# A change to a kernel

A Trainium2 kernel in raw Bass. Each change is traced through the code before it is run; then its result is given, and at the end why.

## The inputs

From the reference program:

~~~python
D_MODEL = 1024
BATCH = 1
SEQ = 512
DEPTH = 2
HEAD_DIM = 64
N_HEADS_A = 8
N_HEADS_B = 8
WIDTH_A = N_HEADS_A * HEAD_DIM
WIDTH_B = N_HEADS_B * HEAD_DIM
DILATED_CONFIGS = ((128, 1), (512, 4), (2048, 16))
SEG = 128
Q_BLOCK = 128
RET_HEADS = 4
RET_QK_DIM = D_MODEL // RET_HEADS
RET_V_DIM = 2 * D_MODEL // RET_HEADS
RET_CHUNK = 128
MLP_HIDDEN = 4 * D_MODEL
RMS_EPS = 1e-6
GN_EPS = 1e-6
EVEN_IN = 3 * WIDTH_A + 3 * WIDTH_B + N_HEADS_B
ODD_IN = 6 * D_MODEL
N_EVEN = (DEPTH + 1) // 2
N_ODD = DEPTH // 2
kernel_name = "hybrid_dilated_fox_retention_trunk"
_drawn_inputs = setup_inputs
def setup_inputs(seed: int = 0) -> dict:
    key = jax.random.key(seed)
    ks = jax.random.split(key, 12)
    f32 = jnp.float32
    out_scale = (2.0 * DEPTH) ** -0.5
    def dense(k, shape, fan_in, scale=1.0):
        return jax.random.normal(k, shape, f32) * (scale * fan_in ** -0.5)
    return {
        "x": jax.random.normal(ks[0], (BATCH, SEQ, D_MODEL), f32),
        "norm_mix_g": 1.0 + 0.02 * jax.random.normal(ks[1], (DEPTH, D_MODEL), f32),
        "norm_ffn_g": 1.0 + 0.02 * jax.random.normal(ks[2], (DEPTH, D_MODEL), f32),
        "even_w_in": dense(ks[3], (N_EVEN, D_MODEL, EVEN_IN), D_MODEL),
        "even_b_f": 2.0 + 0.5 * jax.random.normal(ks[4], (N_EVEN, N_HEADS_B), f32),
        "even_w_out": dense(ks[5], (N_EVEN, WIDTH_A + WIDTH_B, D_MODEL), WIDTH_A + WIDTH_B, out_scale),
        "odd_w_in": dense(ks[6], (N_ODD, D_MODEL, ODD_IN), D_MODEL),
        "odd_w_out": dense(ks[7], (N_ODD, 2 * D_MODEL, D_MODEL), 2 * D_MODEL, out_scale),
        "ffn_w_in": dense(ks[8], (DEPTH, D_MODEL, MLP_HIDDEN), D_MODEL),
        "ffn_w_out": dense(ks[9], (DEPTH, MLP_HIDDEN, D_MODEL), MLP_HIDDEN, out_scale),
        "final_g": 1.0 + 0.02 * jax.random.normal(ks[10], (D_MODEL,), f32),
    }
def setup_inputs(seed=0):
    import zlib
    import numpy as np
    out = dict(_drawn_inputs(seed))
    spreads = {}
    factors = {'norm_mix_g': 3.677, 'norm_ffn_g': 3.289, 'final_g': 2.927}
    for name, (base, spread) in spreads.items():
        noise = np.random.default_rng([zlib.crc32(name.encode()), seed]).standard_normal(out[name].shape)
        drawn = base * np.exp(spread * noise) if base else spread * noise
        out[name] = jnp.asarray(drawn.astype(out[name].dtype))
    for name, factor in factors.items():
        out[name] = (out[name] * factor).astype(out[name].dtype)
    return out
~~~

## The kernel

This version passes the check below. Parts that the changes do not touch are left out, as marked.

~~~python
from contextlib import ExitStack
import numpy as np
import concourse.bass as bass
from concourse import mybir
F32 = mybir.dt.float32
F32R = mybir.dt.float32r
BF16 = mybir.dt.bfloat16
ALU = mybir.AluOpType
ACT = mybir.ActivationFunctionType
P = 128
S = 512
D = 1024
TT = S // P
KT = D // P
HD = 64
WA = 512
NHEAD = 16
NFOX = 8
RH = 4
HID = 4096
CHUNKS = HID // D
EPS = 1e-6
PASSES = ((0, 0), (0, 1), (1, 0))
NEG = -1e30
BIG = 3.0e38
PAN_M0 = 8
PAN_O = PAN_M0 + 4 * CHUNKS
PAN_M1 = PAN_O + 4 * RH
JOB_M0 = 4 * PAN_M0 + 1
JOB_O = JOB_M0 + 16 * CHUNKS
JOB_M1 = JOB_O + 20 * RH
AEV_M0 = 24
AEV_O = AEV_M0 + 8 * CHUNKS
AEV_M1 = AEV_O + 12 * RH
LEV_O = 16
DEV_M0 = 9
DEV_O = DEV_M0 + 8 * CHUNKS
DEV_M1 = DEV_O + 8 * RH
DEV_END = DEV_M1 + 8 * CHUNKS
E_PANELS = [("v", 0), ("qk", 0), ("qk", 1), ("qk", 2), ("v", 1), ("qk", 3), ("out", 0), ("out", 1)]
GATE_JOB = 4
GATE_COLS = 32 + NFOX
def first_bank(jobs, q):
    return 2 + q if q < 2 else (jobs + q) % 2
def e_bank(j):
    return j if j < 4 else j % 2
def e_first_job(n):
    return 4 * n + (1 if n >= 1 else 0)
def e_job_of(pair, which):
    panel = {0: 1, 1: 2, 2: 3, 3: 5}[pair // 2]
    return e_first_job(panel) + 2 * (pair % 2) + which
def e_lev(job):
    return e_aev(job) - (4 if job < e_first_job(4) else 8)
def e_aev(job):
    return job + 1 if job < GATE_JOB else job
STEPS = {7: [(0, None, None, None)],
# ... lines 57 to 72 left out
TAIL = [(None, 15, 14, 6), (None, None, 15, None), (None, None, None, 7)]
EARLY_KT = 6
WARM_UP = 15
PT_BY_SCALAR = (False, False, True)
UNITS = ((3,), (2,), (1, 0))
ORDER = (3, 2, 1, 0)
OFF = {3: 0, 2: 512, 1: 896, 0: 1152}
def pt_count(h, u):
    mine = [v for v in range(3) if PT_BY_SCALAR[v] == PT_BY_SCALAR[u]]
    return PT_BY_SCALAR[u], len(mine) * h + mine.index(u) + 1
def out_bank(j):
    return {27: 2, 28: 3}.get(j, j % 2)
def out_order(at, q):
    return (q % 2, q // 2) if isinstance(at, int) else (q // 4, q % 4)
def trunk(nc, x_in, norm_mix_g, norm_ffn_g, even_w_in, even_b_f, even_w_out, odd_w_in, odd_w_out,
# ... lines 88 to 96 left out
    with ExitStack() as ctx:
        def sb(name, shape, dt=F32):
            return ctx.enter_context(nc.sbuf_tensor(name, shape, dt))
        def sem(name):
            return ctx.enter_context(nc.semaphore(name))
        slots = [[sb(f"w_{part}{s}", [P, 8, 512], F32R) for part in ("hi", "lo")] for s in range(2)]
        raw = sb("raw", [P, 4, 2, 512])
        x_at = nc.sbuf_base
        x = sb("x", [P, TT, D])
        hT = [sb(f"hT_{part}", [P, KT, S], F32R) for part in ("hi", "lo")]
        gain = sb("gain", [P, D])
# ... lines 108 to 110 left out
        arena_r = sb("arena_r", [P, 16, S], F32R)
        x_q = nc.alloc_sbuf_tensor_at("x_q", [P, TT * D], F32R, offset=x_at)
        arena_q = nc.alloc_sbuf_tensor_at("arena_q", [P, 10752], F32R, offset=arena_at)
        arena_f = nc.alloc_sbuf_tensor_at("arena_f", [P, KT * NFOX], F32, offset=arena_r_at)
        ident = sb("ident", [P, P])
        ident_bf = sb("ident_bf", [P, P], BF16)
        causal_bf = sb("causal_bf", [P, P], BF16)
        bias_f = sb("bias_f", [NFOX, 1])
        negmax = sb("negmax", [P, 2, 4])
        den = sb("den", [P, 2, 8])
        rden = sb("rden", [P, 8])
        ssum = sb("ssum", [P, 4])
        var = sb("var", [P, 4])
        rstd = sb("rstd", [P, 4])
        half_neg = sb("half_neg", [P, 1])
        gn_stats = sb("gn_stats", [P, 4, 6])
        gn_mv = sb("gn_mv", [P, 4, 2])
        gn_var = sb("gn_var", [P, 4])
        gn_rstd = sb("gn_rstd", [P, 4])
        wf = arena_f[:, :].rearrange("p (k n) -> p k n", k=KT)
        wf_stack = arena_q[:, 4096 - GATE_COLS * KT:4096].rearrange("p (k n) -> p k n", k=KT)
        v_sb = x[:, 0:2, :].rearrange("p a (b n) -> p (a b) n", b=2)
        q_stack = arena_q[:, 0:2048].rearrange("p (s h n) -> p s h n", s=2, h=2)
        k_stack = arena_q[:, 2048:4096].rearrange("p (s h n) -> p s h n", s=2, h=2)
        k_lo = x_q[:, 2 * D:3 * D].rearrange("p (s n) -> p s n", s=2)
        ROWS = (slice(0, HD), slice(HD, P))
        prob = arena[:, 4096:6656].rearrange("p (s n) -> p s n", s=2)
        probT = arena[:, 6656:7936]
        table = arena[:, 7936:8960].rearrange("p (s n) -> p s n", s=2)
        delta = arena[:, 8960:9472]
        lncount = arena[:, 9472:9984]
        o_sb = arena[:, 9984:10496]
        gate = arena[0:NFOX, 4096:6144].rearrange("p (s n) -> p s n", s=4)
        negc = o_sb[0:NFOX, :]
        causal = table[:, 0, 0:P]
        zeros = arena[:, 10496:10752].bitcast(BF16)
        xn = arena[:, 4096:6144].rearrange("p (s n) -> p s n", s=2)
        junk = arena[:, 6656:7680]
        relu_sb = arena[:, 0:1024].rearrange("p (s n) -> p s n", s=2)
        sq_sb = arena[:, 1024:2048].rearrange("p (s n) -> p s n", s=2)
        rq_parts = arena_q[:, 0:4096].rearrange("p (a w k n) -> p a w k n", a=2, w=2, k=2)
        att_parts = arena_q[:, 4096:6656].rearrange("p (a n) -> p a n", a=2)
        att_tmp = gain[:, :].rearrange("p (s n) -> p s n", s=2)
        y_sb = arena[:, 6656:8704].rearrange("p (t n) -> p t n", t=TT)
        decay = arena[:, 8704:10752].rearrange("p (h n) -> p h n", h=RH)
        rv_parts = [arena_r[:, 8:12, :], arena_r[:, 12:16, :]]
        ATT_OFF = (0, 512, 896, 1152)
        oT = [arena_r[:, 0:8, :], arena_r[:, 8:16, :]]
        hid = oT
        yT = [arena_r[:, 0:4, :], arena_r[:, 4:8, :]]
        bank = [ctx.enter_context(nc.psum_tensor(f"bank{i}", [P, 512], F32)) for i in range(8)]
        raw_landed = [sem(f"raw_landed{c}") for c in range(4)]
        hi_split = sem("hi_split")
        lo_split = sem("lo_split")
        job_done = sem("job_done")
        aev = sem("aev")
        lev = sem("lev")
        dev = sem("dev")
        x_landed = [sem(f"x_landed{t}") for t in range(TT)]
        ident_landed = sem("ident_landed")
        const_landed = sem("const_landed")
        wf_landed = sem("wf_landed")
        gain_landed = sem("gain_landed")
        decay_landed = sem("decay_landed")
        consts_made = sem("consts_made")
        half_made = sem("half_made")
        half_square = sem("half_square")
        sum_joined = sem("sum_joined")
        zeros_made = sem("zeros_made")
        wf_hi = sem("wf_hi")
        wf_lo = sem("wf_lo")
        ss_ready = sem("ss_ready")
        var_ready = sem("var_ready")
        rstd_ready = sem("rstd_ready")
        xn_ready = sem("xn_ready")
        xnT_done = sem("xnT_done")
        hT_hi = sem("hT_hi")
        hT_lo = sem("hT_lo")
        gate_low = sem("gate_low")
        gate_abs = sem("gate_abs")
        gate_min = sem("gate_min")
        gate_exp = sem("gate_exp")
        gate_ln = sem("gate_ln")
        negc_ready = sem("negc_ready")
        negc_saved = sem("negc_saved")
        table_tmp = sem("table_tmp")
        table_ready = sem("table_ready")
        bias_landed = [sem(f"bias_landed{i}") for i in range(2)]
        score_done = sem("score_done")
        logit_ready = sem("logit_ready")
        prob_ready = sem("prob_ready")
# ... lines 202 to 230 left out
        def _(sp):
            def load_x(t):
                sp.dma_start(x[:, t, :], x_tiles[t]).then_inc(x_landed[t], 16)
            def quarter(n, c, srcs):
                if not (isinstance(n, int) and n == 0):
                    sp.wait_ge(lo_split, 4 * n + c - 3)
                for e, src in enumerate(srcs):
                    dst = raw[:, c, e, :]
                    if len(src.shape) == 3:
                        dst = dst.rearrange("p (w n) -> p w n", w=2)
                    sp.dma_start(dst, src).then_inc(raw_landed[c], 16)
            def plain(w, r0, c0):
                return [w[bass.ds(r0 + P * k, P), bass.ds(c0, 512)] for k in range(KT)]
            def query_key(w, c0, width):
                return [w[P * k:P * k + P, bass.ds(c0, 2 * width)].rearrange("p (w n) -> p w n", w=2)[:, :, 0:256]
                        for k in range(KT)]
            def panel(n, srcs):
                for c in range(4):
                    quarter(n, c, srcs[2 * c:2 * c + 2])
            def e_panel(n):
                kind, i = E_PANELS[n]
                if kind == "v":
                    return plain(w_even, 0, 3 * WA * i + 2 * WA)
                if kind == "qk":
                    return query_key(w_even, 3 * WA * (i // 2) + 256 * (i % 2), WA)
                return plain(w_eout, 0, 512 * i)
            load_x(0)
            sp.dma_start(ident[:, :], c_ident).then_inc(ident_landed, 16)
            first = e_panel(0)
            quarter(0, 0, first[0:2])
            quarter(0, 1, first[2:4])
            load_x(1)
            for c in range(2, 4):
                quarter(0, c, first[2 * c:2 * c + 2])
            load_x(2)
            load_x(3)
            with nc.allow_non_contiguous_dma(reason="eight biases, one a partition"):
                for dst, src in ((causal, c_causal), (delta, c_delta), (lncount, c_lncount),
                                 (bias_f[:, :], even_b_f.rearrange("a f -> f a"))):
                    sp.dma_start(dst, src).then_inc(const_landed, 16)
            sp.dma_start(wf[:, :, :], w_even[:, 6 * WA:6 * WA + NFOX].rearrange("(k p) n -> p k n", p=P)
                         ).then_inc(wf_landed, 16)
            for n in range(1, PAN_M0):
                panel(n, e_panel(n))
            sp.wait_ge(pv_done, NHEAD)
            for t in range(3):
                load_x(t)
            def mlp(layer, base, c):
                w1, w2 = ffn_w_in[layer], ffn_w_out[layer]
                for e in range(2):
                    panel(base + 4 * c + e, plain(w1, 0, 1024 * c + 512 * e))
                for e in range(2):
                    panel(base + 4 * c + 2 + e, plain(w2, 1024 * c, 512 * e))
            with sp.Fori(0, CHUNKS) as c:
                mlp(0, PAN_M0, c)
            def head_qk(h):
                v = w_odd[:, 0:2 * D].rearrange("r (w n) -> r w n", w=2)
                return [v[P * k:P * k + P, :, bass.ds(256 * h, 256)] for k in range(KT)]
            def head_out(h):
                return [w_oout[bass.ds(512 * h + P * c, P), 512 * f:512 * f + 512] for c in range(4) for f in range(2)]
            panel(PAN_O, head_qk(0))
            panel(PAN_O + 1, plain(w_odd, 0, 2 * D))
            panel(PAN_O + 2, plain(w_odd, 0, 4 * D))
            with sp.Fori(1, RH) as h:
                panel(PAN_O - 1 + 4 * h, head_qk(h))
                panel(PAN_O + 4 * h, plain(w_odd, 0, 2 * D + 512 * h))
                panel(PAN_O + 1 + 4 * h, plain(w_odd, 0, 4 * D + 512 * h))
                panel(PAN_O + 2 + 4 * h, head_out(h - 1))
            panel(PAN_O + 15, head_out(RH - 1))
            with sp.Fori(0, CHUNKS) as c:
                mlp(1, PAN_M1, c)
            for t in range(TT - 1):
                sp.wait_ge(xn_ready, 16 + t + 1)
                sp.dma_start(out_tiles[t], xn[:, t % 2, :]).then_inc(out_saved[t % 2], 16)
            for f in range(2):
                half = slice(512 * f, 512 * f + 512)
                sp.wait_ge(xn_ready, 16 + TT + f)
                sp.dma_start(out_tiles[TT - 1][:, half], xn[:, 1, half]).then_inc(out_saved[1], 16)
            sp.wait_ge(out_saved[0], 16 * 2)
            sp.wait_ge(out_saved[1], 16 * 3)
        @block.tensor
        def _(pe):
            def job(parity, stat, mov, slot_waits, kts=KT, first=None):
                for k in range(kts):
                    slot_waits(k)
                    for n, (a, b) in enumerate(PASSES):
                        mm = pe.matmul(bank[parity][:, :] if first is None else bank[parity][0:first, :],
                                       stat(k, a), mov(k, b),
                                       start=(k == 0 and n == 0), stop=(k == kts - 1 and n == 2))
                mm.then_inc(job_done, 1)
            def nowait(k):
                pass
            def quarter_wait(n):
                def w(k):
                    if k % 2 == 0:
                        pe.wait_ge(lo_split, 4 * n + k // 2 + 1)
                return w
            def turn_xn(norm, t):
                pe.wait_ge(xn_ready, 4 * norm + t + 1)
                for b in range(2):
                    if t >= 2:
                        pe.wait_ge(hT_lo, 8 * norm + 2 * (t - 2) + b + 1)
                    dst = bank[4 + 2 * (t % 2) + b]
                    for k in range(4):
                        mm = pe.transpose(dst[:, P * k:P * k + P],
                                          xn[:, t % 2, P * (4 * b + k):P * (4 * b + k) + P], ident[:, :])
                    mm.then_inc(xnT_done, 1)
            def first_panel(norm, n, slot):
                w = slots[slot]
                jobs, devs = {1: (JOB_M0, DEV_M0), 2: (JOB_O, DEV_O), 3: (JOB_M1, DEV_M1)}[norm]
                turn_xn(norm, 2)
                for half in range(2):
                    pe.wait_ge(hT_lo, 8 * norm + 4 * half + 4)
                    for q in range(4):
                        if half == 0 and q == 2:
                            turn_xn(norm, 3)
                            pe.wait_ge(dev, devs)
                        dst = bank[first_bank(jobs, q)]
                        c = 256 * half
                        for k in range(KT):
                            if half == 0 and q == 0 and k % 2 == 0:
                                pe.wait_ge(lo_split, 4 * n + k // 2 + 1)
                            for i, (a, b) in enumerate(PASSES):
                                mm = pe.matmul(dst[:, c:c + 256], w[a][:, k, P * q:P * q + P],
                                               hT[b][:, k, c:c + 256],
                                               start=(k == 0 and i == 0), stop=(k == KT - 1 and i == 2))
                        if half == 1:
                            mm.then_inc(job_done, 1)
            def keep_busy(count):
                for _ in range(count):
                    pe.matmul(bank[3][:, :], zeros[:, 0:P], zeros, start=True, stop=True)
            pe.wait_ge(zeros_made, 1)
            keep_busy(WARM_UP)
            pe.wait_ge(ident_landed, 16)
            def scores_unit(h, u):
                q = 3 * h + u
                ready = ((4 * h - 1), 4 * h, 4 * h + 1)[u]
                if ready > 0:
                    pe.wait_ge(logit_ready, ready)
                if u == 0:
                    pe.wait_ge(lev, e_lev(e_job_of(h // 2, 1)))
                dst = bank[2 + q % 2]
                col = 0
                own, head, st = ROWS[h % 2], h % 2, (h // 2) % 2
                fox = h >= 8
                if h == 8 and u == 0:
                    pe.wait_ge(consts_made, 2)
                for tb in UNITS[u]:
                    n = P * (tb + 1)
                    tokens = slice(P * tb, P * tb + P)
                    pe.matmul(dst[:, col:col + n], q_stack[:, st, head, tokens], k_stack[:, st, head, 0:n],
                              start=True, stop=False)
                    mm = pe.matmul(dst[:, col:col + n], q_stack[own, st, head, tokens], k_lo[own, st, 0:n],
                                   start=False, stop=not fox)
                    if fox:
                        mm = pe.matmul(dst[:, col + n - P:col + n], ident_bf[:, :], causal_bf[:, :],
                                       start=False, stop=True)
                    col += n
                mm.then_inc(score_done, 1)
            def pt_wait(h, u):
                by_scalar, count = pt_count(h, u)
                pe.wait_ge(pt_s if by_scalar else pt_v, count)
            def turn_prob(h, u):
                q = 3 * h + u
                pe.wait_ge(prob_ready, 4 * h + (1, 2, 4)[u])
                if q >= 2:
                    pt_wait((q - 2) // 3, (q - 2) % 3)
                dst = bank[4 + q % 2]
                col = 0
                for tb in UNITS[u]:
                    for s in range(tb + 1):
                        mm = pe.transpose(dst[:, col:col + P], prob[:, h % 2, OFF[tb] + P * s:OFF[tb] + P * s + P],
                                          ident[:, :])
                        col += P
                mm.then_inc(ptT_done, 1)
            def gather_values(h):
                if h % 2 == 0 and h >= 2:
                    pe.wait_ge(o_norm, h // 2)
                pe.wait_ge(aev, e_aev(e_first_job(0 if h < 8 else 4) + 3))
                for u in range(3):
                    pt_wait(h, u)
                    for tb in UNITS[u]:
                        for s in range(tb + 1):
                            c = P * tb + HD * (h % 2)
                            o = OFF[tb] + P * s
                            mm = pe.matmul(bank[6][:, c:c + HD], probT[:, o:o + P],
                                           v_sb[:, s, HD * (h % 8):HD * (h % 8) + HD],
                                           start=(s == 0), stop=(s == tb))
                mm.then_inc(pv_done, 1)
            def turn_output(pair):
                pe.wait_ge(o_norm, pair + 1)
                if pair:
                    pe.wait_ge(oT_lo, pair)
                for t in range(TT):
                    mm = pe.transpose(bank[7][:, P * t:P * t + P], o_sb[:, P * t:P * t + P], ident[:, :])
                mm.then_inc(oT_done, 1)
            def out_part(j, ks):
                n = 6 + (j - e_first_job(6)) // 4
# ... lines 429 to 437 left out
                if ks[-1] == KT - 1:
                    mm.then_inc(job_done, 1)
            def e_job_free(j):
                if j < 2:
                    return
                p = {29: 25, 30: 26}.get(j, j - 2)
                if p == GATE_JOB:
                    pe.wait_ge(dev, 1)
                elif p < 4 or 17 <= p < 21:
                    pe.wait_ge(aev, e_aev(p))
                elif p < 25:
                    pe.wait_ge(lev, e_lev(p))
                else:
                    pe.wait_ge(dev, 1 + p - 24)
            def value_part(q, c):
                pe.wait_ge(lo_split, c + 1)
                pe.wait_ge(hT_lo, 2 * q + 1 + c // 2)
                w = slots[0]
                for k in (2 * c, 2 * c + 1):
                    for i, (a, b) in enumerate(PASSES):
                        mm = pe.matmul(bank[e_bank(q)][:, :], hT[a][:, k, P * q:P * q + P], w[b][:, k, :],
                                       start=(k == 0 and i == 0), stop=(k == KT - 1 and i == 2))
                if c == 3:
                    mm.then_inc(job_done, 1)
            turn_xn(0, 0)
            keep_busy(WARM_UP // 2)
# ... lines 464 to 473 left out
            def project(j, k, stat, mov):
                if k == 0:
                    e_job_free(j)
                for i, (a, b) in enumerate(PASSES):
                    mm = pe.matmul(bank[e_bank(j)][:, :], stat(k, a), mov(k, b), start=(k == 0 and i == 0),
                                   stop=(k == KT - 1 and i == 2))
                if k == KT - 1:
                    mm.then_inc(job_done, 1)
            pe.wait_ge(wf_lo, 1)
            e_job_free(GATE_JOB)
            for k in range(KT):
                mm = pe.matmul(bank[GATE_JOB % 2][0:GATE_COLS, :], wf_stack[:, k, :], hT[0][:, k, :],
                               start=(k == 0), stop=(k == KT - 1))
                if k < KT - 1:
                    for kk in (k, KT - 1) if k == 0 else (k,):
                        pe.matmul(bank[GATE_JOB % 2][0:NFOX, :], wf_stack[:, kk, 0:NFOX], hT[1][:, kk, :],
                                  start=False, stop=False)
            mm.then_inc(job_done, 1)
            def k_tile(j, k):
                n = (j - 1) // 4
# ... lines 494 to 508 left out
            def attention(h, g, v, pair, n):
                u, what = n // 3, n % 3
                if n == 9:
                    if pair is not None:
                        turn_output(pair)
                elif what == 0 and h is not None:
                    scores_unit(h, u)
                elif what == 1 and u == 0 and v is not None:
                    gather_values(v)
                elif what == 2 and g is not None:
                    turn_prob(g, u)
            def beside(steps, jobs_k):
                pieces = 10 * len(steps)
                for i, (j, k) in enumerate(jobs_k):
                    k_tile(j, k)
                    for n in range(i * pieces // len(jobs_k), (i + 1) * pieces // len(jobs_k)):
                        attention(*steps[n // 10], n % 10)
# ... lines 526 to 537 left out
            for j in range(29, 33):
                e_job_free(j)
                out_part(j, range(KT))
                if j in (30, 31):
                    turn_xn(1, j - 30)
            def mlp(c, pan, jobs, avs, dvs, first=None, last=None):
                if first is not None:
                    first_panel(first, pan, 0)
                for j in range(0 if first is None else 4, 8):
                    w = slots[j // 4]
                    if j < 2:
                        pe.wait_ge(dev, dvs + 8 * c - 1 + j)
                    else:
                        pe.wait_ge(aev, avs + 8 * c + j - 1)
                    waits = quarter_wait(pan + 4 * c + j // 4) if j % 4 == 0 else nowait
                    col = P * (j % 4)
                    job((jobs + j) % 2, lambda k, a: w[a][:, k, col:col + P], lambda k, b: hT[b][:, k, :], waits)
                for q in range(8):
                    w = slots[q // 4]
                    if q < 2:
                        pe.wait_ge(aev, avs + 8 * c + 7 + q)
                    else:
                        pe.wait_ge(dev, dvs + 8 * c + q - 1)
                    waits = quarter_wait(pan + 4 * c + 2 + q // 4) if q % 4 == 0 else nowait
                    def both(k, waits=waits, q=q):
                        waits(k)
                        if q == 0:
                            pe.wait_ge(hid_lo, (avs_hid[jobs]) + 8 * c + k + 1)
                    t = q % 4
                    job((jobs + q) % 2, lambda k, a: hid[a][:, k, P * t:P * t + P], lambda k, b: w[b][:, k, :], both)
                    if last is not None and q in (5, 6):
                        turn_xn(last, q - 5)
# ... lines 570 to 594 left out
            def r_qk(h, n, s):
                w = slots[s]
                for q in range(4):
                    r_free(h, "qk", q)
                    job((JOB_O + q) % 2, lambda k, a: w[a][:, k, P * q:P * q + P], lambda k, b: hT[b][:, k, :],
                        quarter_wait(n) if q == 0 else nowait)
            def r_vg(h, n, s, stage):
                w = slots[s]
                for q in range(4):
                    r_free(h, stage, q)
                    job((JOB_O + q) % 2, lambda k, a: hT[a][:, k, P * q:P * q + P], lambda k, b: w[b][:, k, :],
                        quarter_wait(n) if q == 0 else nowait)
            def r_scores(h):
                for s in range(4):
# ... lines 609 to 613 left out
                    for k in range(2):
                        for i, (a, b) in enumerate(PASSES):
                            mm = pe.matmul(bank[2 + s % 2][:, 0:n], rq_parts[:, a, 1, k, P * s:P * s + P],
                                           rq_parts[:, b, 0, k, S - n:S],
                                           start=(k == 0 and i == 0), stop=(k == 1 and i == 2))
                    mm.then_inc(rs_done, 1)
            def r_values(h):
                pe.wait_ge(lev, LEV_O + 8 * h + 8)
                for t in range(4):
                    pe.wait_ge(att_ready, 4 * h + t + 1)
                    if not (isinstance(h, int) and h == 0):
                        pe.wait_ge(yT_lo, 4 * h - 3 + t)
                    for s in range(t + 1):
                        o = ATT_OFF[s] + P * (t - s)
                        for i, (a, b) in enumerate(PASSES):
                            mm = pe.matmul(bank[4 + t][:, :], att_parts[:, a, o:o + P], rv_parts[b][:, s, :],
                                           start=(s == 0 and i == 0), stop=(s == t and i == 2))
                    mm.then_inc(ro_done, 1)
            def r_turn(h):
                for k in range(4):
                    for t in range(4):
                        if k == 0:
                            pe.wait_ge(y_ready, 4 * h + t + 1)
                        mm = pe.transpose(bank[4 + k][:, P * t:P * t + P], y_sb[:, t, P * k:P * k + P], ident[:, :])
                    mm.then_inc(yT_done, 1)
            def r_out(h, n, s, at):
                w = [slots[s][b][:, :, :].rearrange("p (k f) n -> p k (f n)", f=2) for b in range(2)]
# ... lines 641 to 643 left out
                    def waits(k, q=q):
                        if q == 0:
                            pe.wait_ge(lo_split, 4 * n + k + 1)
                            pe.wait_ge(yT_lo, 4 * h + k + 1)
# ... lines 648 to 670 left out
        def _(act):
            def split(n, c, slot, first_job=None):
                if first_job is not None:
                    act.wait_ge(job_done, first_job)
                act.wait_ge(raw_landed[c], 32 * n + 32)
                nc.scalar.activation(slots[slot][0][:, 2 * c:2 * c + 2, :], raw[:, c], ACT.Copy).then_inc(hi_split, 1)
# ... lines 677 to 689 left out
            def hT_parts(norm, t):
                for b in range(2):
                    act.wait_ge(xnT_done, 8 * norm + 2 * t + b + 1)
                    nc.scalar.activation(hT[0][:, 4 * b:4 * b + 4, P * t:P * t + P],
                                         bank[4 + 2 * (t % 2) + b][:, :].rearrange("p (k n) -> p k n", k=4),
                                         ACT.Copy).then_inc(hT_hi, 1)
# ... lines 696 to 725 left out
            def exps(h, tbs):
                for tb in tbs:
                    c = ORDER.index(tb)
                    act.wait_ge(logit_ready, 4 * h + c + 1)
                    n = P * (tb + 1)
                    v = prob[:, h % 2, OFF[tb]:OFF[tb] + n]
                    pair, k = h // 2, 2 * tb + h % 2
                    nc.scalar.activation(v, v, ACT.Exp, bias=negmax[:, h % 2, c:c + 1], scale=-1.0,
                                         accum_out=den[:, pair % 2, k:k + 1]).then_inc(prob_ready, 1)
            def output_hi(pair):
                act.wait_ge(oT_done, pair + 1)
                nc.scalar.activation(oT[0][:, pair, :], bank[7][:, :], ACT.Copy).then_inc(oT_hi, 1)
            def copy_turned(g, u):
                act.wait_ge(ptT_done, 3 * g + u + 1)
                o, n = OFF[UNITS[u][0]], (512, 384, 384)[u]
                nc.scalar.activation(probT[:, o:o + n], bank[4 + (3 * g + u) % 2][:, 0:n],
                                     ACT.Copy).then_inc(pt_s, 1)
            def step(h, g, v, pair):
                for u in range(3):
                    if h is not None:
                        exps(h, UNITS[u])
                    if g is not None and PT_BY_SCALAR[u]:
                        copy_turned(g, u)
                if pair is not None:
                    output_hi(pair)
            for n, (kind, i) in enumerate(E_PANELS):
                for q in range(4):
# ... lines 753 to 762 left out
                    if kind == "qk":
# ... lines 764 to 768 left out
                        for head, own in enumerate(ROWS):
# ... lines 770 to 772 left out
                            else:
                                for rows in ROWS:
                                    last = nc.scalar.activation(k_stack[rows, st, head, :], src[own, :], ACT.Copy)
                        last.then_inc(aev, 1)
                    for st in STEPS.get(j, []):
                        step(*st)
# ... lines 779 to 786 left out
                if n == 5:
                    for st in TAIL:
                        step(*st)
            def mlp(c, pan, jobs, hids, last=False, first=False):
                for j in range(8):
                    parity = first_bank(jobs, j) if first else (jobs + j) % 2
                    n = 4 * c + j // 4
                    split(pan + n + 1, j % 4, (j // 4 + 1) % 2, jobs + 16 * c + j if j % 4 == 0 else None)
                    act.wait_ge(job_done, jobs + 16 * c + j + 1)
                    nc.scalar.activation(relu_sb[:, j % 2, :], bank[parity][:, :], ACT.Relu).then_inc(aev, 1)
                    act.wait_ge(sq_ready, hids + 8 * c + j + 1)
                    nc.scalar.activation(hid[0][:, j, :], sq_sb[:, j % 2, :], ACT.Copy).then_inc(hid_hi, 1)
                for q in range(8):
                    if not (last and q >= 4):
                        n = 4 * c + 2 + q // 4
                        split(pan + n + 1, q % 4, (q // 4 + 1) % 2, jobs + 16 * c + 8 + q if q % 4 == 0 else None)
# ... lines 803 to 807 left out
            def r_evac(h, n, s, stage, jobs):
                for q in range(4):
                    split(n + 1, q, 1 - s, jobs if q == 0 else None)
                    act.wait_ge(job_done, jobs + q + 1)
                    src = bank[first_bank(JOB_O, q) if isinstance(h, int) and stage == "qk" else (JOB_O + q) % 2][:, :]
                    if stage == "qk":
                        dst = rq_parts[:, 0, q // 2, q % 2, :]
                    else:
                        dst = (rv_parts[0] if stage == "v" else y_sb)[:, q, :]
                    nc.scalar.activation(dst, src, ACT.Silu if stage == "g" else ACT.Copy).then_inc(aev, 1)
            def r_att_hi(h):
                for s in range(4):
                    o, n = ATT_OFF[s], S - P * s
                    act.wait_ge(att_prod, 4 * h + s + 1)
                    nc.scalar.activation(att_parts[:, 0, o:o + n], att_tmp[:, s % 2, 0:n], ACT.Copy).then_inc(att_hi, 1)
            def r_scale(h):
                for t in range(4):
                    act.wait_ge(gn_r, 4 * h + t + 1)
                    act.wait_ge(y_part, 4 * h + t + 1)
                    nc.scalar.activation(y_sb[:, t, :], y_sb[:, t, :], ACT.Copy,
                                         scale=gn_rstd[:, t:t + 1]).then_inc(y_ready, 1)
            def r_turn(h):
                for k in range(4):
                    act.wait_ge(yT_done, 4 * h + k + 1)
                    nc.scalar.activation(yT[0][:, k, :], bank[4 + k][:, :], ACT.Copy).then_inc(yT_hi, 1)
            def r_out_split(n, s, jobs):
                for c in range(4):
                    split(n + 1, c, 1 - s, jobs if c == 0 else None)
# ... lines 836 to 858 left out
        def _(dve):
            def split(n, c, slot):
                dve.wait_ge(hi_split, 4 * n + c + 1)
                nc.vector.tensor_tensor(slots[slot][1][:, 2 * c:2 * c + 2, :], raw[:, c],
                                        slots[slot][0][:, 2 * c:2 * c + 2, :].bitcast(F32),
                                        ALU.subtract).then_inc(lo_split, 1)
            def variance(norm, t):
                dve.wait_ge(ss_ready, 4 * norm + t + 1)
                if norm == 4 and t == TT - 1:
                    nc.vector.tensor_tensor(ssum[:, t:t + 1], ssum[:, t:t + 1], ssum[:, 0:1],
                                            ALU.add).then_inc(sum_joined, 1)
                    dve.wait_ge(sum_joined, 1)
                nc.vector.tensor_scalar(var[:, t:t + 1], ssum[:, t:t + 1], 1.0 / D, EPS, ALU.mult,
                                        ALU.add).then_inc(var_ready, 1)
# ... lines 873 to 885 left out
            def hT_parts(norm, t):
                for b in range(2):
                    dve.wait_ge(hT_hi, 8 * norm + 2 * t + b + 1)
                    hi = hT[0][:, 4 * b:4 * b + 4, P * t:P * t + P].bitcast(F32)
                    nc.vector.tensor_tensor(hT[1][:, 4 * b:4 * b + 4, P * t:P * t + P],
                                            bank[4 + 2 * (t % 2) + b][:, :].rearrange("p (k n) -> p k n", k=4),
                                            hi, ALU.subtract).then_inc(hT_lo, 1)
            def residual(parity, f, t, jobs_done):
                dve.wait_ge(job_done, jobs_done)
                v = x[:, t, 512 * f:512 * f + 512]
                nc.vector.tensor_tensor(v, bank[parity][:, :], v, ALU.add).then_inc(dev, 1)
            def norm_of(t):
                variance(0, t)
                normed(0, t)
# ... lines 900 to 918 left out
            def logits(h, u):
# ... lines 920 to 930 left out
                for tb in UNITS[u]:
# ... lines 932 to 934 left out
                    nc.vector.tensor_tensor_reduce(
                        out=prob[:, h % 2, OFF[tb]:OFF[tb] + n], in0=bank[2 + (3 * h + u) % 2][:, col:col + n],
                        in1=tab, scale=-1.0, scalar=BIG, op0=ALU.add, op1=ALU.min,
                        accum_out=negmax[:, h % 2, c:c + 1]).then_inc(logit_ready, 1)
                    col += n
            def copy_turned(g, u):
                dve.wait_ge(ptT_done, 3 * g + u + 1)
                o, n = OFF[UNITS[u][0]], (512, 384, 384)[u]
                nc.vector.tensor_copy(probT[:, o:o + n], bank[4 + (3 * g + u) % 2][:, 0:n]).then_inc(pt_v, 1)
# ... lines 944 to 957 left out
            def output_lo(pair):
                dve.wait_ge(oT_hi, pair + 1)
                nc.vector.tensor_tensor(oT[1][:, pair, :], bank[7][:, :], oT[0][:, pair, :].bitcast(F32),
                                        ALU.subtract).then_inc(oT_lo, 1)
            def step(h, g, v, pair):
                for u in range(3):
                    if h is not None:
                        logits(h, u)
                    if g is not None and not PT_BY_SCALAR[u]:
                        copy_turned(g, u)
                if v is not None and v % 2 == 1:
                    normalise(v // 2)
                if pair is not None:
                    output_lo(pair)
            for n, (kind, i) in enumerate(E_PANELS):
                for q in range(4):
                    j = e_first_job(n) + q
                    if kind != "out":
                        split(n + 1, q, (n + 1) % 2)
                    if kind == "qk":
                        pair, which = 2 * i + q // 2, q % 2
                        dve.wait_ge(aev, e_aev(j))
                        st, src = pair % 2, bank[j % 2]
                        for head, own in enumerate(ROWS):
                            if which == 0:
                                last = nc.vector.scalar_tensor_tensor(
                                    out=q_stack[ROWS[1 - head], st, head, :], in0=src[own, :], scalar=HD ** -0.5,
                                    in1=q_stack[own, st, head, :].bitcast(F32), op0=ALU.mult, op1=ALU.subtract)
                            else:
                                last = nc.vector.tensor_tensor(k_lo[own, st, :], src[own, :],
                                                               k_stack[own, st, head, :].bitcast(F32), ALU.subtract)
                        last.then_inc(lev, 1)
                    if kind == "out":
                        if i == 0 and q < 3:
                            dve.wait_ge(x_landed[q], 32)
                        residual(out_bank(j), i, q, j + 1)
                        split(n + 1, q, (n + 1) % 2)
                    if kind == "out" and i == 1:
                        variance(1, q)
                        normed(1, q)
                        if q >= 1:
                            hT_parts(1, q - 1)
                    for st in STEPS.get(j, []):
                        step(*st)
                if n == 5:
                    for st in TAIL:
                        step(*st)
                if n == 0:
                    dve.wait_ge(gate_low, 1)
                    nc.vector.scalar_tensor_tensor(out=gate[:, 0, :], in0=bank[GATE_JOB % 2][0:NFOX, :],
                                                   scalar=bias_f[:, 0:1], in1=gate[:, 2, :], op0=ALU.add,
                                                   op1=ALU.add).then_inc(dev, 1)
                    dve.wait_ge(dev, 1)
                    nc.vector.scalar_tensor_tensor(out=gate[:, 1, :], in0=gate[:, 0, :], scalar=-1.0, in1=gate[:, 0, :],
                                                   op0=ALU.mult, op1=ALU.max).then_inc(gate_abs, 1)
# ... lines 1013 to 1015 left out
                    nc.vector.tensor_tensor_scan(negc, gate[:, 1, :], gate[:, 3, :], 0.0, ALU.add,
                                                 ALU.subtract).then_inc(negc_ready, 1)
            hT_parts(1, TT - 1)
            def mlp(c, pan, jobs, avs, hids, norm=None):
                for j in range(8):
                    split(pan + 4 * c + j // 4 + 1, j % 4, (j // 4 + 1) % 2)
                    dve.wait_ge(hid_lo, hids + 8 * c + j - 1) if (hids or j >= 2 or not isinstance(c, int)) else None
                    dve.wait_ge(aev, avs + 8 * c + j + 1)
                    nc.vector.tensor_tensor(sq_sb[:, j % 2, :], relu_sb[:, j % 2, :], relu_sb[:, j % 2, :],
                                            ALU.mult).then_inc(sq_ready, 1)
                    dve.wait_ge(hid_hi, hids + 8 * c + j + 1)
                    nc.vector.tensor_tensor(hid[1][:, j, :], sq_sb[:, j % 2, :], hid[0][:, j, :].bitcast(F32),
                                            ALU.subtract).then_inc(hid_lo, 1)
                for q in range(8):
                    if not (norm == 4 and q >= 4):
                        split(pan + 4 * c + 3 + q // 4, q % 4, (q // 4 + 1) % 2)
                    residual((jobs + q) % 2, q // 4, q % 4, jobs + 16 * c + 8 + q + 1)
                    if norm is not None and q >= 4:
                        t = q % 4
                        variance(norm, t)
                        normed(norm, t)
                        if t >= 1 and norm < 4:
                            hT_parts(norm, t - 1)
                if norm is not None and norm < 4:
                    hT_parts(norm, TT - 1)
# ... lines 1041 to 1044 left out
            def r_split(n, s):
                for c in range(4):
                    split(n + 1, c, 1 - s)
            def r_lo(h, n, s, stage):
                for q in range(4):
                    split(n + 1, q, 1 - s)
                    src = bank[first_bank(JOB_O, q) if isinstance(h, int) and stage == "qk" else (JOB_O + q) % 2]
                    if stage == "qk":
                        hi, lo = (rq_parts[:, a, q // 2, q % 2, :] for a in range(2))
                    else:
                        hi, lo = (rv_parts[a][:, q, :] for a in range(2))
                    dve.wait_ge(aev, AEV_O + 12 * h + (0 if stage == "qk" else 4) + q + 1)
                    nc.vector.tensor_tensor(lo, src[:, :], hi.bitcast(F32), ALU.subtract).then_inc(lev, 1)
            def r_decay(h, table_row):
                def product(s):
                    n = S - P * s
                    if s == 0 and isinstance(h, int):
                        dve.wait_ge(xn_ready, 12)
                    if s >= 2:
                        dve.wait_ge(att_ready, 4 * h + s - 1)
                    dve.wait_ge(rs_done, 4 * h + s + 1)
                    nc.vector.tensor_tensor(att_tmp[:, s % 2, 0:n], bank[2 + s % 2][:, 0:n],
                                            table_row(n), ALU.mult).then_inc(att_prod, 1)
                def low(s):
                    o, n = ATT_OFF[s], S - P * s
                    dve.wait_ge(att_hi, 4 * h + s + 1)
                    nc.vector.tensor_tensor(att_parts[:, 1, o:o + n], att_tmp[:, s % 2, 0:n],
                                            att_parts[:, 0, o:o + n].bitcast(F32), ALU.subtract).then_inc(att_ready, 1)
# ... lines 1073 to 1078 left out
                def stats(t):
                    nc.vector.bn_stats(gn_stats[:, t, :], bank[4 + t][:, :]).then_inc(gn_st, 1)
                def aggregate(t):
                    nc.vector.bn_aggr(gn_mv[:, t, :], gn_stats[:, t, :]).then_inc(gn_ag, 1)
# ... lines 1083 to 1103 left out
            def r_turn(h):
                for k in range(4):
                    dve.wait_ge(yT_hi, 4 * h + k + 1)
                    nc.vector.tensor_tensor(yT[1][:, k, :], bank[4 + k][:, :], yT[0][:, k, :].bitcast(F32),
                                            ALU.subtract).then_inc(yT_lo, 1)
            def r_out(n, s, jobs, norm=None):
# ... lines 1110 to 1119 left out
                if norm is not None:
                    hT_parts(norm, TT - 1)
            dve.wait_ge(decay_landed, 16)
            r_lo(0, PAN_O, 0, "qk")
# ... lines 1124 to 1137 left out
            r_out(PAN_O + 15, 1, JOB_O + 72, norm=3)
            with dve.Fori(0, CHUNKS - 1) as c:
                mlp(c, PAN_M1, JOB_M1, AEV_M1, 32)
            mlp(CHUNKS - 1, PAN_M1, JOB_M1, AEV_M1, 32, norm=4)
        @block.gpsimd
        def _(pool):
            nc.gpsimd.memset(arena[:, 10496:10752], 0.0).then_inc(zeros_made, 1)
            nc.gpsimd.memset(half_neg[:, :], -0.5).then_inc(half_made, 1)
            def load_gain(norm):
                if norm:
                    pool.wait_ge(xn_ready, 4 * norm)
                pool.dma_start(gain[:, :], gains[norm].to_broadcast([P, D])).then_inc(gain_landed, 16)
            def inv_std(norm):
                for t in range(TT):
                    pool.wait_ge(var_ready, 4 * norm + t + 1)
                    nc.gpsimd.tensor_tensor(rstd[:, t:t + 1], var[:, t:t + 1], half_neg[:, :],
                                            ALU.pow).then_inc(rstd_ready, 1)
            load_gain(0)
            pool.wait_ge(half_made, 1)
            inv_std(0)
            load_gain(1)
            for h in range(8):
                if h == 0:
                    pool.wait_ge(consts_made, 2)
                if h >= 2:
                    pool.wait_ge(logit_ready, 4 * (h - 1))
                nc.gpsimd.tensor_scalar(table[:, h % 2, :], delta, -(2.0 ** -(h + 1)), None,
                                        ALU.mult).then_inc(table_tmp, 1)
                pool.wait_ge(table_tmp, h + 1)
                nc.gpsimd.tensor_tensor(table[:, h % 2, :], table[:, h % 2, :], lncount,
                                        ALU.add).then_inc(table_ready, 1)
                if h == 1:
                    pool.wait_ge(negc_ready, 1)
                    pool.dma_start(negc_dram, negc).then_inc(negc_saved, 16)
            pool.wait_ge(negc_saved, 16)
            for h in range(8, 16):
                pool.wait_ge(logit_ready, 4 * (h - 1))
                pool.dma_start(table[:, h % 2, :], negc_dram[h - 8:h - 7, :].to_broadcast([P, S])
                               ).then_inc(bias_landed[h % 2], 16)
            inv_std(1)
            load_gain(2)
            pool.dma_start(decay, c_decay).then_inc(decay_landed, 16)
            inv_std(2)
            def gn_inv_std(h):
                for t in range(4):
                    pool.wait_ge(gn_v, 4 * h + t + 1)
                    nc.gpsimd.tensor_tensor(gn_rstd[:, t:t + 1], gn_var[:, t:t + 1], half_neg[:, :],
                                            ALU.pow).then_inc(gn_r, 1)
            with pool.Fori(0, RH) as h:
                gn_inv_std(h)
            pool.wait_ge(att_ready, 4 * RH)
            load_gain(3)
            inv_std(3)
            load_gain(4)
            inv_std(4)
_INS = ["x", "norm_mix_g", "norm_ffn_g", "even_w_in", "even_b_f", "even_w_out", "odd_w_in", "odd_w_out",
# ... lines 1194 to 1208 left out
def kernel(**inputs):
# ... lines 1210 to 1213 left out
    for name, a in [(n, inputs[n]) for n in _INS] + list(constants().items()):
        a = np.ascontiguousarray(a)
        arrays[f"in_{name}"] = a
        args.append(nc.dram_tensor(f"in_{name}", a.shape, mybir.dt.from_np(a.dtype), kind="ExternalInput").ap())
    args.append(nc.dram_tensor("out_0", (1, S, D), F32, kind="ExternalOutput").ap())
    negc_dram = nc.dram_tensor("negc_dram", (NFOX, S), F32, kind="Internal").ap()
# ... lines 1220 to 1223 left out
~~~

## The check

Each version is built for the chip and then run in the instruction-level simulator with its race detector on. The run must end, and the outputs must be finite and agree with the reference within bounds. A version can fail by a data race, a semaphore race, a deadlock, NaN or inf, wrong values, a read of memory that it has not written, or a refusal by the build. The simulator fills memory that was never written with NaN and refuses most reads of bytes that still belong to an earlier tile.

## Change 1, to the kernel above

~~~diff
--- before.py
+++ after.py
@@ -132,7 +132,7 @@
         v_sb = x[:, 0:2, :].rearrange("p a (b n) -> p (a b) n", b=2)
         q_stack = arena_q[:, 0:2048].rearrange("p (s h n) -> p s h n", s=2, h=2)
         k_stack = arena_q[:, 2048:4096].rearrange("p (s h n) -> p s h n", s=2, h=2)
-        k_lo = x_q[:, 2 * D:3 * D].rearrange("p (s n) -> p s n", s=2)
+        k_lo = x_q[:, 2 * D:4 * D].rearrange("p (s h n) -> p s h n", s=2, h=2)
         ROWS = (slice(0, HD), slice(HD, P))
         prob = arena[:, 4096:6656].rearrange("p (s n) -> p s n", s=2)
         probT = arena[:, 6656:7936]
@@ -177,6 +177,7 @@
         half_square = sem("half_square")
         sum_joined = sem("sum_joined")
         zeros_made = sem("zeros_made")
+        k_zeros = sem("k_zeros")
         wf_hi = sem("wf_hi")
         wf_lo = sem("wf_lo")
         ss_ready = sem("ss_ready")
@@ -273,7 +274,7 @@
             for n in range(1, PAN_M0):
                 panel(n, e_panel(n))
             sp.wait_ge(pv_done, NHEAD)
-            for t in range(3):
+            for t in range(TT):
                 load_x(t)
             def mlp(layer, base, c):
                 w1, w2 = ffn_w_in[layer], ffn_w_out[layer]
@@ -371,8 +372,10 @@
                     pe.wait_ge(lev, e_lev(e_job_of(h // 2, 1)))
                 dst = bank[2 + q % 2]
                 col = 0
-                own, head, st = ROWS[h % 2], h % 2, (h // 2) % 2
+                head, st = h % 2, (h // 2) % 2
                 fox = h >= 8
+                if h == 0 and u == 0:
+                    pe.wait_ge(k_zeros, 2)
                 if h == 8 and u == 0:
                     pe.wait_ge(consts_made, 2)
                 for tb in UNITS[u]:
@@ -380,7 +383,7 @@
                     tokens = slice(P * tb, P * tb + P)
                     pe.matmul(dst[:, col:col + n], q_stack[:, st, head, tokens], k_stack[:, st, head, 0:n],
                               start=True, stop=False)
-                    mm = pe.matmul(dst[:, col:col + n], q_stack[own, st, head, tokens], k_lo[own, st, 0:n],
+                    mm = pe.matmul(dst[:, col:col + n], q_stack[:, st, head, tokens], k_lo[:, st, head, 0:n],
                                    start=False, stop=not fox)
                     if fox:
                         mm = pe.matmul(dst[:, col + n - P:col + n], ident_bf[:, :], causal_bf[:, :],
@@ -984,11 +987,11 @@
                                     out=q_stack[ROWS[1 - head], st, head, :], in0=src[own, :], scalar=HD ** -0.5,
                                     in1=q_stack[own, st, head, :].bitcast(F32), op0=ALU.mult, op1=ALU.subtract)
                             else:
-                                last = nc.vector.tensor_tensor(k_lo[own, st, :], src[own, :],
+                                last = nc.vector.tensor_tensor(k_lo[own, st, head, :], src[own, :],
                                                                k_stack[own, st, head, :].bitcast(F32), ALU.subtract)
                         last.then_inc(lev, 1)
                     if kind == "out":
-                        if i == 0 and q < 3:
+                        if i == 0:
                             dve.wait_ge(x_landed[q], 32)
                         residual(out_bank(j), i, q, j + 1)
                         split(n + 1, q, (n + 1) % 2)
@@ -1156,6 +1159,8 @@
             pool.wait_ge(half_made, 1)
             inv_std(0)
             load_gain(1)
+            for head, own in enumerate(ROWS):
+                nc.gpsimd.memset(k_lo[ROWS[1 - head], :, head, :], 0.0).then_inc(k_zeros, 1)
             for h in range(8):
                 if h == 0:
                     pool.wait_ge(consts_made, 2)
~~~

### Trace

1. The diff, in order.
- `k_lo`: from `x_q[:, 2 * D:3 * D]` shaped [P, 2, 512] to `x_q[:, 2 * D:4 * D]` shaped [P, 2, 2, 512], so x tile 3 is borrowed besides tile 2.
- `k_zeros`: a new semaphore.
- SP reload: `range(3)` becomes `range(TT)`, so tile 3 is loaded twice.
- `scores_unit`: `own` is dropped, and a wait `k_zeros >= 2` is added at h = 0, u = 0.
- Second score matmul: 64 rows become 128, with `k_lo` indexed by `head`.
- DVE low part of K: written to `k_lo[own, st, head, :]`.
- Residual: the `x_landed[q] >= 32` wait now covers q = 3.
- Pool: two memsets of the opposite halves of `k_lo`, each incrementing `k_zeros` by 1.

2. Shape and place. `x_q` starts at `x_at`, taken just before `x` is allocated, with TT*D = 4096 elements per partition. The slice 2048:4096 has 2048 = 2*2*512 elements. Slot st = 0 is elements 2048 to 3071 (tile 2), and st = 1 is 3072 to 4095 (tile 3). `v_sb` uses tiles 0 and 1 only, so nothing overlaps and no space is added.

3. Arithmetic. For head 0, `q_stack` rows 0..63 hold the high part of Q and rows 64..127 the low part, from `out=q_stack[ROWS[1 - head], st, head, :]`. `k_stack` holds high K in both halves. The first matmul therefore gives (q_hi + q_lo)·k_hi. The second formerly gave q_hi·k_lo over 64 rows. It now adds q_lo times the opposite rows of `k_lo`, and this is the same sum only if those rows are zero. Head 1 mirrors it.

4. Are all opposite rows zeroed? The loop gives head = 0: rows 64..127, both st, head index 0; head = 1: rows 0..63, both st, head index 1. DVE writes rows 0..63 at head 0 and rows 64..127 at head 1. For each st and head the two together fill all 128 rows, with no shared byte. The memsets and DVE writes cannot conflict, and the zeros survive all eight pairs, because no later write inside attention names those rows.

5. Could the memset destroy x tiles 2 and 3 before norm 0 has read them? On Pool it follows `inv_std(0)`, which waits `var_ready` up to 4, and `load_gain(1)`, whose `pool.wait_ge(xn_ready, 4 * norm)` is a wait for 4. The body of `normed` is left out; what the printed lines show is that PE takes `xn_ready >= 4 * norm + t + 1` as tile t of `xn` being finished, so 4 means all four tiles. The square sums precede that through `ss_ready` and `var_ready`. The first x DMAs are ordered by the same chain. The gain DMA between the wait and the memset touches only `gain`.

6. Could DVE overwrite tile 3 early? Tile 3 is first touched by pair 1, st = 1. With `e_first_job(1)` = 5, pair 0's K job is 6 and pair 1's K job is 8. DVE waits `aev >= e_aev(j)`, for an evacuation of a projection of all 512 tokens. That needs hT of all four tiles, hence all four `xn` tiles. The early reads of tile 3 are over.

7. Does PE see zeros before its first read? Pair 0 head 0 is the first entry, `STEPS = {7: [(0, None, None, None)],`. At h = 0, u = 0 PE waits `k_zeros >= 2`. Only the two memsets increment it, once each, so 2 cannot be met with one outstanding. The Trainium skill's GPSIMD page says that an instruction completes for its semaphore when all eight cores' writes have landed. Later heads follow on the PE queue, after the same wait. The DVE half is covered by `lev >= e_lev(e_job_of(h // 2, 1))`: the increment sits on the second head's instruction, as before, and DVE is strict FIFO.

8. Is a deadlock possible? Pool's memsets need `xn_ready` 4, which norm 0 produces without attention. The tables come after the memsets on Pool and are first needed with the logits. No wait before `k_zeros` on Pool depends on a score, so the cycle does not exist.

9. Reuse of a slot: pair 2 writes st = 0 again while pair 0 might still be read. The write stays at the same point of the DVE program, after `aev` for the job, and the reader is still `scores_unit` for the pair two back. The evacuation's guard on ACT is in lines left out. The number of slots (two) and the moments of write and last read are unchanged. Tile 3 now serves odd pairs and has no other user in attention.

10. The reload. SP waits `pv_done >= NHEAD` = 16. Head 15's values need its turned probabilities, hence its logits and scores, so every read of `k_lo` has ended; the low K writes and memsets ended before those scores. The DMA into tile 3 is ordered after all of them. `x_landed[3]` goes 16, then 32.

11. The reader of tile 3: in panel 6, `residual(out_bank(j), i, q, j + 1)` at q = 3 now waits 32. Each load adds a full 16, and the second is issued only after attention, so 32 means both landed. Panel 7, i = 1, comes later on DVE. Norm 1 reads x after the residuals. Without the widened reload, tile 3 would hold K data; both hunks supply it. SP is held only as it was for tiles 0 to 2.

12. Matmul legality: both operands have 128 partitions starting at 0, float32r, and at most 512 output columns. Start and stop flags and banks 2 and 3 are unchanged. Zero rows add 0 with finite q_lo; q_lo rows are written by the Q job, whose `lev` precedes the K job's, so no NaN arises.

13. Memset legality: Pool, SBUF, 64 partitions from 64 or 0, two runs of 512 with a step of 1024 elements, 4-byte aligned, float32r output. The Trainium skill lists `memset` among GPSIMD operations and does not say whether a float32r output is refused. Zero needs no rounding. This is the one unproven operand, and no printed line shows a refusal.

14. Forecast: values, ordering and counts all close. The riskiest new access is the Pool memset over x tiles 2 and 3, closed by `pool.wait_ge(xn_ready, 4 * norm)` before it and `pe.wait_ge(k_zeros, 2)` after it. What remains is a possible build objection to the memset's dtype. The version is expected to pass.

Verdict before the run: it passes the check (chance of passing: 77 in 100).

### Result

The version was refused by the build.

~~~text
AssertionError: memset: ap has dtype dt.float32r, which MEMSET cannot write (the compiler back end fails NEFF generation with NCC_IXCG864, an ISA check); memset a float32 bitcast of the access pattern instead, ap.bitcast(dt.float32), which fills it with the constant's float32 bits (a float32r matmul truncates the low 12 mantissa bits of whatever the tile holds)
  line 1225, in kernel: trunk(nc, *args, negc_dram)
  line 1145, in trunk: @block.gpsimd
  line 1163, in _: nc.gpsimd.memset(k_lo[ROWS[1 - head], :, head, :], 0.0).then_inc(k_zeros, 1)
~~~

## Trying a fix

Step 13 named the memset's float32r output as the one unproven operand, and the message confirms it: `k_lo` is a view of `x_q`, declared F32R, and MEMSET cannot write dt.float32r. The repair tried here supplies a float32 access pattern over the same bytes, at this call alone.

~~~diff
--- before.py
+++ after.py
@@ -1161,5 +1161,5 @@
             load_gain(1)
             for head, own in enumerate(ROWS):
-                nc.gpsimd.memset(k_lo[ROWS[1 - head], :, head, :], 0.0).then_inc(k_zeros, 1)
+                nc.gpsimd.memset(k_lo[ROWS[1 - head], :, head, :].bitcast(F32), 0.0).then_inc(k_zeros, 1)
             for h in range(8):
                 if h == 0:
~~~

The bitcast keeps rows, offsets and counts and changes only the dtype, as the subtractions already do with `.bitcast(F32)`. Zero has the same bits in both types, so the matmul reads exact zeros. The new risks are a bitcast refused on the strided three-dimensional view, a producer check wanting float32r data for the matmul, and a race on x tiles 2 and 3 that the build refusal hid. The waits on `xn_ready` and `k_zeros` argue against the last. Chance of passing: 83 in 100.

The patched version failed with a data race.

~~~text
RaceCondition: Serialization hazard (Pool instruction with Q7 core 0 writing SBUF partitions 64-79 then Pool instruction with Q7 core 4 writing SBUF partitions 64-79): the earlier instruction is Pool instruction #14 and engine Pool is only synchronized with Pool instructions through #12 when the current instruction issues; two Q7 cores both reading, or both writing, the same 16 SBUF partitions at the same time can corrupt data and hang the Pool engine (seen on trn2 hardware). Make the Pool engine wait for the earlier instruction's completion before it issues the current one.
Earlier instruction:
I-9414 :  PL Memset out=[dt.float32@x_q_49_set+264192:[[4096, 64], [1024, 2], [1, 512]]] mode=Const constant=0  update:S[k_zeros]++1
Current instruction:
[cut]
~~~

### A second try, on top of the first

The first try cured its fault: the build accepts the float32 memset, and a race the refusal hid now shows. The earlier instruction, Pool #14, is the first memset: 264192 = 64 * 4096 + 2048, so rows 64-127 of head index 0. Cores count from the start partition, so core 0 writes 64-79. The current instruction is cut. The second memset covers rows 0-63 and cannot put core 4 there; an operand of 128 rows from 0 does, so it is most likely the `tensor_scalar` into `table[:, h % 2, :]` at h = 0. Its wait on `consts_made` says nothing of the memsets, and `xn_ready` reaches only the earlier Pool work, hence #12. Change 1 added the memsets with only PE waiting on them. Pool must wait too: one wait after the loop covers every later instruction.

~~~diff
--- before.py
+++ after.py
@@ -1162,4 +1162,5 @@
             for head, own in enumerate(ROWS):
                 nc.gpsimd.memset(k_lo[ROWS[1 - head], :, head, :].bitcast(F32), 0.0).then_inc(k_zeros, 1)
+            pool.wait_ge(k_zeros, 2)
             for h in range(8):
                 if h == 0:
~~~

Only the two memsets raise `k_zeros`, so a count of 2 means both have completed before any table work issues on Pool. The memsets need no wait between them: rows 64-127 and 0-63 are disjoint. They depend on nothing after this wait, so no deadlock arises. The remaining risk is a fault the race stopped the run before reaching, such as ordering of tile 3 in its reload or in left-out evacuation guards. Chance of passing: 88 in 100.

The patched version passed the check.

The run confirms both hunks together, though not on a chip; the build had already accepted the bitcast alone. The two patches together cure both faults. Waiting for 2 also holds `table` work for the second memset, whose cores 0 to 3 keep their usual partitions. The hazard itself asks only that the first memset has ended, and a wait for 1 between the two memsets would say that, because the second has not been issued there. No printed line shows another place to mend.

## Why change 1 failed

The deciding rule is the builder's: MEMSET cannot write a float32r access pattern, whatever the constant. Before the change no printed memset met it, because `half_neg` takes `sb`'s default `F32` and the other memset goes through `arena`, not `arena_q`. The float32 bits of 0.0 are all zero, so truncating the low 12 mantissa bits changes nothing.

The runs showed a second fault. In a Pool compute instruction the Q7 cores are counted from the operand's start partition, so a memset that starts at row 64 gives those rows to other cores than an instruction that starts at row 0. Two Q7 cores both reading, or both writing, the same 16 partitions at the same time are a hazard on trn2, even on different bytes. The Trainium skill's GPSIMD page says that consecutive Pool instructions are no barrier between the cores. Before the change every printed Pool compute instruction started at partition 0, so each core kept its own partitions and needed no wait for this.

On a chip. The build refuses this version, so no program exists and nothing reaches a chip.

The trace in hindsight. Step 13 met the right operand, "float32r output", and rightly called it unproven. The false part is the forecast that step 14 draws: it expects a pass although "Zero needs no rounding" and the absence of a printed refusal do not settle legality. The value written does not decide whether an instruction can encode the output dtype. The printed code gave a warning: `x_q` and `arena_q` are separate `F32R` names beside `x` and `arena`, and neither memset of the first version goes through an `F32R` name.

Step 14's "ordering and counts all close" was wrong as well. Steps 4 and 7 looked at shared bytes and at PE as the reader, and none asked how Pool's next instruction meets a memset that starts at partition 64. Step 13 even wrote down "64 partitions from 64 or 0". The patched version needed a wait on Pool itself. Step 7 is right that 2 needs both increments, and the patched version uses that same count.

Step 2's 2048 elements for `k_lo` and step 11's count of 32 for `x_landed[3]` hold on recount.

To carry over. When a change adds a memset over a view, trace the view to its allocation and check that MEMSET can write that dtype: float32r is refused whatever the constant, and a float32 bitcast of the same bytes is accepted. For a Pool compute instruction, then count the cores from its start partition and compare with the Pool compute instructions around it: where two of them have different cores both reading, or both writing, the same 16 partitions and nothing else orders them, make Pool wait for the earlier one. Different start partitions alone ask for no wait, as the two memsets on disjoint rows show.
